# A change to a kernel

A Trainium2 kernel in Tile. Each change is traced through the code before it is run; then its result is given, and at the end why.

## The inputs

From the reference program:

~~~python
D_MODEL = 2048
BATCH = 1
SEQ = 256
DEPTH = 1
GRID_W = 64
HEAD_DIM = 128
NA_HEADS = 8
NA_WIDTH = NA_HEADS * HEAD_DIM
NA_WIN_ROWS = 8
NA_WIN_COLS = 16
DIFF_HEADS = 4
DIFF_QK_DIM = HEAD_DIM
DIFF_V_DIM = 2 * HEAD_DIM
DIFF_QK_WIDTH = DIFF_HEADS * 2 * DIFF_QK_DIM
DIFF_WIDTH = DIFF_HEADS * DIFF_V_DIM
MIX_WIDTH = NA_WIDTH + DIFF_WIDTH
IN_WIDTH = 3 * NA_WIDTH + 2 * DIFF_QK_WIDTH + DIFF_WIDTH
D_FF = -(-8 * D_MODEL // (3 * 256)) * 256
REL_BUCKETS = 32
REL_MAX_DIST = 128
Q_BLOCK = 128
LN_EPS = 1e-5
DEEPNORM_ALPHA = (2.0 * DEPTH) ** 0.25
DEEPNORM_BETA = (8.0 * DEPTH) ** -0.25
kernel_name = "hybrid_natten_diffattn_deepnorm_encoder"
_drawn_inputs = setup_inputs
def setup_inputs(seed: int = 0) -> dict:
    key = jax.random.key(seed)
    ks = jax.random.split(key, 20)
    f32 = jnp.float32
    beta = DEEPNORM_BETA
    col_scale = np.ones((IN_WIDTH,), dtype=np.float32)
    col_scale[2 * NA_WIDTH:3 * NA_WIDTH] = beta
    col_scale[IN_WIDTH - DIFF_WIDTH:] = beta
    w_in = jax.random.normal(ks[1], (DEPTH, D_MODEL, IN_WIDTH), f32) * (D_MODEL ** -0.5) * jnp.asarray(col_scale)
    return {
        'x': jax.random.normal(ks[0], (BATCH, SEQ, D_MODEL), f32),
        'ln_in_g': 1.0 + 0.02 * jax.random.normal(ks[2], (D_MODEL,), f32),
        'ln_in_b': 0.02 * jax.random.normal(ks[3], (D_MODEL,), f32),
        'w_in': w_in,
        'na_rpb': 0.1 * jax.random.normal(ks[4], (DEPTH, NA_HEADS, 2 * NA_WIN_ROWS - 1, 2 * NA_WIN_COLS - 1), f32),
        'lambda_q1': 0.1 * jax.random.normal(ks[5], (DEPTH, DIFF_QK_DIM), f32),
        'lambda_k1': 0.1 * jax.random.normal(ks[6], (DEPTH, DIFF_QK_DIM), f32),
        'lambda_q2': 0.1 * jax.random.normal(ks[7], (DEPTH, DIFF_QK_DIM), f32),
        'lambda_k2': 0.1 * jax.random.normal(ks[8], (DEPTH, DIFF_QK_DIM), f32),
        'diff_subln_g': 1.0 + 0.02 * jax.random.normal(ks[9], (DEPTH, DIFF_V_DIM), f32),
        'rel_bias_table': 0.1 * jax.random.normal(ks[10], (REL_BUCKETS, DIFF_HEADS), f32),
        'w_out': jax.random.normal(ks[11], (DEPTH, MIX_WIDTH, D_MODEL), f32) * (MIX_WIDTH ** -0.5) * beta,
        'ln1_g': 1.0 + 0.02 * jax.random.normal(ks[12], (DEPTH, D_MODEL), f32),
        'ln1_b': 0.02 * jax.random.normal(ks[13], (DEPTH, D_MODEL), f32),
        'w_gate': jax.random.normal(ks[14], (DEPTH, D_MODEL, D_FF), f32) * (D_MODEL ** -0.5) * beta,
        'w_up': jax.random.normal(ks[15], (DEPTH, D_MODEL, D_FF), f32) * (D_MODEL ** -0.5) * beta,
        'w_down': jax.random.normal(ks[16], (DEPTH, D_FF, D_MODEL), f32) * (D_FF ** -0.5) * beta,
        'ln2_g': 1.0 + 0.02 * jax.random.normal(ks[17], (DEPTH, D_MODEL), f32),
        'ln2_b': 0.02 * jax.random.normal(ks[18], (DEPTH, D_MODEL), f32),
    }
def setup_inputs(seed=0):
    import zlib
    import numpy as np
    out = dict(_drawn_inputs(seed))
    spreads = {}
    factors = {'na_rpb': 32.744,
     'lambda_k2': 7.165,
     'diff_subln_g': 22.679,
     'ln1_g': 7.96,
     'ln1_b': 7.7,
     'ln2_g': 7.858,
     'ln2_b': 8.027}
    for name, (base, spread) in spreads.items():
        noise = np.random.default_rng([zlib.crc32(name.encode()), seed]).standard_normal(out[name].shape)
        drawn = base * np.exp(spread * noise) if base else spread * noise
        out[name] = __import__('jax').numpy.asarray(drawn.astype(out[name].dtype))
    for name, factor in factors.items():
        out[name] = (out[name] * factor).astype(out[name].dtype)
    return out
~~~

## The kernel

This version passes the check below. Parts that the changes do not touch are left out, as marked.

~~~python
from contextlib import ExitStack
import numpy as np
import concourse.bass as bass
import concourse.tile as tile
from concourse import mybir
from concourse._compat import with_exitstack
F32 = mybir.dt.float32
F32R = mybir.dt.float32r
AF = mybir.ActivationFunctionType
ALU = mybir.AluOpType
AX = mybir.AxisListType
P = 128
S = 256
D = 2048
KT = D // P
# ... lines 16 to 35 left out
AGAIN = 3
# ... lines 37 to 52 left out
class Timed:
# ... lines 54 to 69 left out
        at = np.array([ap.offset % dims[0][0] if dims[0][0] > 0 else 0])
# ... lines 71 to 77 left out
    def note(self, name, op, outs, ins):
# ... lines 79 to 82 left out
        if op == "dma_start":
            dims = [c for _, c in list(outs[0].ap)]
            rows = np.prod(dims[:-1])
# ... lines 86 to 91 left out
        else:
            first = str(ins[0].dtype) if ins else ""
# ... lines 94 to 119 left out
class Banks:
# ... lines 121 to 126 left out
    def take(self):
        self.settle()
        t = self.pool.tile([P, 512], F32, tag="acc", name=self.nm("acc"))
        if self.count < 8:
            self.count += 1
        else:
            old = min(self.left, key=lambda b: self.nc.idle(b))
            self.left.remove(old)
            self.nc.follows(t, old)
        return t
    def side(self):
        t = self.take()
        self.passing.append(t)
        return t
    def give(self, t):
        self.left.append(t)
# ... lines 143 to 146 left out
class Side:
    def __init__(self, nc, banks):
        self.nc, self.banks = nc, banks
        self.tasks = []
    def add(self, gen, first=False):
        task = [None, gen]
        self.tasks.insert(0 if first else len(self.tasks), task)
# ... lines 154 to 162 left out
    def at(self, task):
        engine, aps = task[0]
        when = self.nc.ready(*aps)
        return max(when, self.banks.next_idle()) if engine == "pe" else when
    def elementwise(self, now, backlog):
        for _ in range(4):
# ... lines 169 to 179 left out
    def best(self):
        self.look()
        stages = [(self.at(t), i) for i, t in enumerate(self.tasks) if t[0] is not None and t[0][0] == "pe"]
# ... lines 183 to 190 left out
    def drain_until(self, cond):
        for _ in range(1000):
            self.look()
            if cond():
                return
            for task in list(self.tasks):
                if task[0] is not None:
                    self.advance(task)
                    break
        raise RuntimeError("side work does not end")
@with_exitstack
def layer_kernel(ctx: ExitStack, tc: tile.TileContext, A: dict, out: bass.AP):
    nc = Timed(tc.nc)
    ctx.enter_context(tc.manual_schedule())
    const = ctx.enter_context(tc.tile_pool(name="const", bufs=1))
    small = ctx.enter_context(tc.tile_pool(name="small", bufs=4))
    tmp = ctx.enter_context(tc.tile_pool(name="tmp", bufs=2))
    slab = ctx.enter_context(tc.tile_pool(name="slab", bufs=SLOTS))
    dram = ctx.enter_context(tc.tile_pool(name="dram", bufs=1, space=bass.MemoryType.DRAM))
    ps = ctx.enter_context(tc.tile_pool(name="ps", bufs=8, space=bass.MemoryType.PSUM))
    uid = [0]
    def nm(s):
        uid[0] += 1
        return f"{s}_{uid[0]}"
    taken, left_over = [], []
    def slot(shape, dt=F32):
        t = slab.tile(shape, dt, tag="slab", name=nm("sl"))
        if len(taken) + len(left_over) >= SLOTS and left_over:
            old = min(left_over, key=lambda x: nc.idle(x))
            left_over.remove(old)
            nc.follows(t, old)
        taken.append(t)
        return t
    def room():
        return SLOTS - len(taken)
    def leave(*tiles):
        for t in tiles:
            taken.remove(t)
            left_over.append(t)
    uses = {}
    def used(key, n, *tiles):
        uses[key] = uses.get(key, 0) + 1
        if uses[key] == n:
            leave(*tiles)
    rings = {}
    def ring(tag, bufs, shape=(P, 2, S), dt=F32):
        tiles = rings.setdefault(tag, [])
        tiles.append(tmp.tile(list(shape), dt, tag=tag, name=nm(tag), bufs=bufs))
        if len(tiles) > bufs:
            nc.follows(tiles[-1], tiles[-1 - bufs])
        return tiles[-1]
    banks = Banks(nc, ps, nm)
    bank, acc_bank = banks.side, banks.take
    h = [[slot([P, 1024]) for _ in range(2)] for _ in range(2)]
    def chunk(ts, c):
        return ts[c // 2][:, (c % 2) * 512 : (c % 2) * 512 + 512]
    def load_x(t):
        for c in range(4):
            nc.sync.dma_start(chunk(h[t], c), A["x"][0, t * P : (t + 1) * P, c * 512 : (c + 1) * 512])
    def bcast_vec(ap):
        ts = [slot([P, 1024]) for _ in range(2)]
        for i in range(2):
            nc.gpsimd.dma_start(ts[i], ap[:, i * 1024 : (i + 1) * 1024].to_broadcast([P, 1024]))
        return ts
    units = []
    def add_group(name, ks, srcs, lhs, seven=None):
        for i, k in enumerate(ks):
            un = dict(group=name, k=k, first=i == 0, last=i == len(ks) - 1, srcs=srcs, lhs=lhs)
            un["pairs"] = seven is not None
            un["seven"] = un["pairs"] and k // 2 in seven
            units.append(un)
    W_IN = A["w_in"][0]
    W_OUT = A["w_out"][0]
    W_G = A["w_gate"][0]
    W_U = A["w_up"][0]
    W_D = A["w_down"][0]
    hT, mixT, h1T, mid = {}, {}, {}, {}
    for name, off in (("dq", 3072), ("dk", 4096), ("dv", 5120), ("nq", 0), ("nk", 1024), ("nv", 2048)):
        add_group(name, range(KT), [W_IN[:, off : off + 1024]], hT)
    for n in range(2):
        add_group(("o", n), list(range(8, 16)) + list(range(8)), [W_OUT[:, n * 1024 : (n + 1) * 1024]], mixT)
    def add_f(c):
        add_group(("f", c), range(KT), [W_G[:, c * 512 : (c + 1) * 512], W_U[:, c * 512 : (c + 1) * 512]], h1T)
    add_f(NFC - 1)
    for j in range(NSG):
        for name, w in (("g", W_G), ("u", W_U)):
            add_group((name, j), range(KT), [w[:, j * 1024 : (j + 1) * 1024]], h1T, SEVEN)
    for c in range(2 * NSG, NFC - 1):
        add_f(c)
    for n in range(2):
        ks = range(KF) if n == 0 else [k + i for k in range(KF - 2, -1, -2) for i in range(2)]
        add_group(("d", n), ks, [W_D[:, n * 1024 : (n + 1) * 1024]], mid, SEVEN_D[n])
    U = len(units)
    raw, wh, wl = {}, {}, {}
    h_d = dram.tile([2 * P, D], F32, name="h_d")
    mid_d = dram.tile([NFC * P, 1024], F32, name="mid_d")
    def splits_mid(u):
        g, k = units[u]["group"], units[u]["k"]
        return g == ("d", 0) and k % 4 == 0 or g == ("d", 1) and k % 4 == 2 and k // 4 < AGAIN
    def load(u):
# ... lines 291 to 301 stand in the diff
        if splits_mid(u):
            c = un["k"] // 4
            side.drain_until(lambda: have.get(("mid whole", c), 0) == 2)
            mid_whole[c] = slot([P, 2, 4, P])
            nc.sync.dma_start(mid_whole[c], mid_d[c * P : (c + 1) * P, :])
        elif un["group"] == ("d", 1) and un["seven"] and un["k"] % 2 == 0 and un["k"] // 4 >= AGAIN:
            i = un["k"] // 2
            mid_pair[i] = slot([P, 2, 2, P])
            nc.sync.dma_start(
                mid_pair[i],
                mid_d[i // 2 * P : (i // 2 + 1) * P, :].rearrange("p (a b) -> p a b", b=512)[
                    :, :, i % 2 * 256 : (i % 2 + 1) * 256
                ],
            )
        r = slot([P, 1024])
        raw[u] = r
        k, srcs = units[u]["k"], units[u]["srcs"]
        w = 1024 // len(srcs)
        for i, src in enumerate(srcs):
            nc.sync.dma_start(r[:, i * w : (i + 1) * w], src[k * P : (k + 1) * P, :])
    def split_hi(u):
        wh[u] = slot([P, 1024], F32R)
        nc.scalar.activation(wh[u], raw[u], AF.Copy)
    def split_lo(u):
        wl[u] = slot([P, 1024], F32R)
        nc.vector.tensor_tensor(wl[u], raw[u], wh[u].bitcast(F32), op=ALU.subtract)
    acc = {}
    def tokens(x, t):
        return x[:, t] if len(x.shape) == 3 else x[:, t * P : (t + 1) * P]
    def mm_step(t, u):
        un = units[u]
        if un["first"]:
            acc[t] = [acc_bank() for _ in range(2)]
        a0, a1 = acc[t]
        xh, xl = un["lhs"][un["k"]]
        xh, xl = tokens(xh, t), tokens(xl, t)
        st, sp = un["first"], un["last"]
# ... lines 339 to 345 left out
        if t == 1:
            leave(hi, lo)
            g, k = un["group"], un["k"]
            if k % 4 == 3:
                if g == "nv":
                    leave(*hT_tiles[k // 4])
                elif g == ("o", 1):
                    leave(*mixT_tiles[k // 4])
    def mm_step32(t, u, lhs):
        un = units[u]
        if un["first"]:
            acc[t] = [acc_bank() for _ in range(2)]
        for i, a in enumerate(acc[t]):
            nc.tensor.matmul(
                a, lhs[un["k"]], raw[u][:, i * 512 : (i + 1) * 512], start=un["first"], stop=un["last"]
            )
    FFN = 8 * KT
    SG = FFN + KT
    SE = SG + 2 * NSG * KT
    WARM = 14
    NF0 = 8
    NF1 = 8
    L1 = 5
    L2 = 8
    R0 = 3
    R1 = 8
    AHEAD = 7
    AHEAD_S = 24
    AHEAD_N = 14
    NPRE = 7
    NPRE_S = 8
    KEPT = 6
    stats, mv, rstd = {}, {}, {}
    def ln_chunk(key, c, src):
        if key not in stats:
            stats[key] = small.tile([P, 4, 6], F32, tag="stats", name=nm("stats"))
        nc.vector.bn_stats(stats[key][:, c, :], src)
    def rsqrt(dst, src, mul, post=None):
        nc.gpsimd.tensor_scalar(dst, src, mul, EPS, op0=ALU.mult, op1=ALU.add)
        w = dst.shape[1]
        nc.gpsimd.tensor_tensor(dst, dst, mhalf if w == 1 else mhalf.to_broadcast([P, w]), op=ALU.pow)
        if post is not None:
            nc.gpsimd.tensor_scalar(dst, dst, post, 0.0, op0=ALU.mult, op1=ALU.add)
    def ln_end(key):
        mv[key] = small.tile([P, 2], F32, tag="mv", name=nm("mv"))
        nc.vector.bn_aggr(mv[key], stats[key])
        rstd[key] = small.tile([P, 1], F32, tag="rstd", name=nm("rstd"))
        rsqrt(rstd[key], mv[key][:, 1:2], 1.0)
    def ln_scale(key, y, g):
# ... lines 395 to 400 stand in the diff
        tiles[j] = (hi, lo)
        for i in range(4):
            store[4 * j + i] = (hi[:, i, :], lo[:, i, :])
    def pe_transpose4(nat):
        bk = bank()
        for i in range(4):
            nc.tensor.transpose(out=bk[:, i * P : (i + 1) * P], in_=nat[:, i * P : (i + 1) * P], identity=ident)
        return bk
    side = Side(nc, banks)
    have = {}
    hT_tiles, h1T_tiles, mid_tiles, mixT_tiles = {}, {}, {}, {}
    def evac_T(bk, hi, lo, t):
        bv = bk.rearrange("p (a b) -> p a b", b=P)
        hs, ls = hi[:, :, t * P : (t + 1) * P], lo[:, :, t * P : (t + 1) * P]
# ... lines 415 to 433 stand in the diff
            bk = pe_transpose4(chunk(h[t], c))
            if key == "1":
# ... lines 436 to 466 stand in the diff
            yield None
        yield "act", [f]
        nc.scalar.activation(hi, f, AF.Copy)
# ... lines 470 to 484 stand in the diff
            nc.vector.tensor_tensor(f[:, 0], cd[:, 0], ab[:, 0], op=ALU.subtract)
            nc.vector.tensor_tensor(f[:, 3], cd[:, 0], cd[:, 1], op=ALU.subtract)
            nc.vector.tensor_tensor(f[:, 1], cd[:, 1], f[:, 0], op=ALU.subtract)
            nc.vector.tensor_tensor(f[:, 2], ab[:, 1], f[:, 1], op=ALU.subtract)
        else:
# ... lines 490 to 496 stand in the diff
            form_slots.append(parts)
        elif len(halves) % 2 == 0:
            halves.append(slot([P, 2, 2, 2, P], F32R))
            form_slots.append(halves[-1])
            parts = halves[-1][:, 0]
        else:
            parts = halves[-1][:, 1]
            halves.append(None)
        yield "act", [f]
        nc.scalar.activation(parts[:, 0], f, AF.Copy)
# ... lines 507 to 521 stand in the diff
    load(0)
    load(1)
    load_x(1)
    for u in range(2, NPRE):
        load(u)
    mhalf = const.tile([P, 1], F32, name="mhalf")
    nc.gpsimd.memset(mhalf, -0.5)
    bk = bank()
# ... lines 530 to 574 stand in the diff
    rel = const.tile([32, DF_H], F32, name="rel")
    subg = const.tile([P, 2], F32, name="subg")
    nlam = const.tile([P, 1], F32, name="nlam")
    t5 = []
    def setup():
        onehot = slot([32, 512])
        nc.gpsimd.dma_start(onehot, A["c_onehot"])
        nc.gpsimd.dma_start(rel, A["rel_bias_table"])
        lv = slot([P, 4, P])
        for i, n in enumerate(("lambda_q1", "lambda_k1", "lambda_q2", "lambda_k2")):
            nc.gpsimd.dma_start(lv[:, i, :], A[n].to_broadcast([P, P]))
        with nc.allow_non_contiguous_dma(reason="256 scalars"):
            nc.gpsimd.dma_start(subg, A["diff_subln_g"].rearrange("o (j p) -> p (o j)", p=P))
        nc.gpsimd.dma_start(cap, A["c_cap"])
        yield "pe", [rel, onehot]
        bk = bank()
        nc.tensor.matmul(bk[:DF_H, :], rel, onehot, start=True, stop=True)
        diag = small.tile([DF_H, 512], F32, tag="diag", name="diag", bufs=1)
        nc.vector.tensor_copy(diag, bk[:DF_H, :])
        leave(onehot)
        diag_d = dram.tile([DF_H, 512], F32, name="diag_d")
        nc.gpsimd.dma_start(diag_d, diag)
        yield "dve", [diag]
        for qt in range(2):
            t5.append(slot([P, DF_H, S]))
            nc.gpsimd.dma_start(
                t5[qt],
                bass.AP(tensor=diag_d.tensor, offset=diag_d.offset + qt * P, ap=[[1, P], [512, DF_H], [1, S]]),
            )
        lp = small.tile([P, 2, P], F32, tag="lp", name="lp", bufs=1)
        nc.vector.tensor_tensor(lp, lv[:, 0:4:2, :], lv[:, 1:4:2, :], op=ALU.mult)
        leave(lv)
        ls = const.tile([P, 2], F32, name="ls")
# ... lines 608 to 611 left out
        nc.vector.tensor_tensor(nlam, ls[:, 1:2], ls[:, 0:1], op=ALU.subtract)
        nc.vector.tensor_scalar(nlam, nlam, -LAM_INIT, None, op0=ALU.add)
        have["setup"] = 1
    qk = {}
    vt = {}
    def split_out(dst, src):
        hi, lo = dst
        nc.scalar.activation(hi, src, AF.Copy)
        nc.vector.tensor_tensor(lo, src, hi.bitcast(F32), op=ALU.subtract)
# ... lines 621 to 625 left out
    def cut(parts, *index):
        return tuple(x[index] for x in parts)
    def qk_side(name, t, nat):
        for n in range(2):
            if (name, n) not in qk:
                qk[name, n] = (slot([P, 4, S], F32R), slot([P, 4, S], F32R))
            src = nat[:, n * 512 : (n + 1) * 512]
            yield "pe", [src]
            bk = pe_transpose4(src)
            cols = slice(t * P, (t + 1) * P)
            split_out(cut(qk[name, n], ALL, ALL, cols), bk.rearrange("p (a b) -> p a b", b=P))
            have[name] = have.get(name, 0) + 1
        leave(nat)
    def heads(name, hm):
        return cut(qk[name, hm // 4], ALL, hm % 4, ALL)
    def softmax(s, bk, bias, sums):
        mx = small.tile([P, 2], F32, tag="mx", name=nm("mx"), bufs=8)
        for i in range(2):
            nc.vector.tensor_tensor_reduce(
                out=s[:, i, :],
                in0=bk[:, i * S : (i + 1) * S],
                in1=bias[i],
                scale=1.0,
                scalar=-3.0e38,
                op0=ALU.add,
# ... lines 651 to 653 left out
        nc.vector.tensor_scalar(mx, mx, -1.0, None, op0=ALU.mult)
        yield "act", [mx]
        for i in range(2):
            nc.scalar.activation(s[:, i, :], s[:, i, :], AF.Exp, bias=mx[:, i : i + 1], accum_out=sums[:, i : i + 1])
        yield "dve", [s, sums]
        nc.vector.reciprocal(sums, sums)
    def probs_T(blocks, dsts):
        bk = bank()
        for kt in range(2):
            for qt in range(2):
                nc.tensor.transpose(
                    out=bk[:, kt * S + qt * P : kt * S + (qt + 1) * P],
                    in_=blocks[qt][:, kt * P : (kt + 1) * P],
                    identity=ident,
                )
        for kt in range(2):
            split_out(dsts[kt], bk[:, kt * S : (kt + 1) * S])
    free = dict(s=4, o=2, nb=2)
    def take(what, n):
        while free[what] < n:
            yield None
        free[what] -= n
    def diff_head(hd):
        while have.get("dq", 0) < 4 or have.get("dk", 0) < 4 or "setup" not in have:
            yield None
        yield from take("s", 2)
        w = []
        for qt in range(2):
            yield "pe", [x for n in ("dq", "dk") for m in range(2) for x in heads(n, 2 * hd + m)]
            bk = bank()
            for m in range(2):
                mm3(
                    bk[:, m * S : (m + 1) * S],
                    cut(heads("dq", 2 * hd + m), ALL, slice(qt * P, (qt + 1) * P)),
                    heads("dk", 2 * hd + m),
                )
            s = ring("s", 4)
            r = small.tile([P, 2], F32, tag="sums", name=nm("sums"), bufs=8)
            yield from softmax(s, bk, [t5[qt][:, hd, ::-1]] * 2, r)
            nc.vector.tensor_tensor(r[:, 1:2], r[:, 1:2], nlam, op=ALU.mult)
            nc.vector.tensor_scalar(s[:, 1, :], s[:, 1, :], r[:, 1:2], None, op0=ALU.mult)
            nc.vector.scalar_tensor_tensor(s[:, 0, :], s[:, 0, :], r[:, 0:1], s[:, 1, :], op0=ALU.mult, op1=ALU.add)
# ... lines 696 to 699 left out
        free["s"] += 2
        while "dv" not in have or have["dv"] < 2:
            yield None
        yield from take("o", 1)
        yield "pe", [*pt[0], *pt[1], *vt["dv", 0], *vt["dv", 1]]
        bk = bank()
        for qt in range(2):
            for kt in range(2):
                mm3(
                    bk[:, qt * S : (qt + 1) * S],
                    cut(pt[kt], ALL, slice(qt * P, (qt + 1) * P)),
                    cut(vt["dv", kt], ALL, slice(hd * S, (hd + 1) * S)),
# ... lines 712 to 714 left out
        for n in ("dq", "dk"):
            used((n, hd // 2), 2, *qk[n, hd // 2])
        used("dv", DF_H, *vt["dv", 0], *vt["dv", 1], *t5)
        o = ring("o", 2)
        ms = small.tile([P, 2], F32, tag="ms", name=nm("ms"))
        for qt in range(2):
            nc.scalar.activation(o[:, qt, :], bk[:, qt * S : (qt + 1) * S], AF.Square, accum_out=ms[:, qt : qt + 1])
        rs = small.tile([P, 2], F32, tag="rs", name=nm("rs"))
        rsqrt(rs, ms, 1.0 / S, 1.0 - LAM_INIT)
        for qt in range(2):
            nc.vector.tensor_scalar(o[:, qt, :], bk[:, qt * S : (qt + 1) * S], rs[:, qt : qt + 1], None, op0=ALU.mult)
        yield "pe", [o]
        bk = bank()
        for half in range(2):
            for qt in range(2):
                nc.tensor.transpose(
                    out=bk[:, half * S + qt * P : half * S + (qt + 1) * P],
                    in_=o[:, qt, half * P : (half + 1) * P],
                    identity=ident,
# ... lines 734 to 738 left out
        for half in range(2):
            i = 2 * (hd % 2) + half
            src = bk[:, half * S : (half + 1) * S]
            nc.scalar.activation(hi[:, i, :], src, AF.Copy, scale=subg[:, half : half + 1])
            nc.vector.scalar_tensor_tensor(
                lo[:, i, :], src, subg[:, half : half + 1], hi[:, i, :].bitcast(F32), op0=ALU.mult, op1=ALU.subtract
            )
            have["mix", 8 + 2 * hd + half] = 1
        free["o"] += 1
    rpb = A["na_rpb"]
    def na_bias(hd):
        nb = ring("nb", 2)
# ... lines 751 to 760 left out
    def na_head(hd):
        yield from take("nb", 1)
        yield "pool", []
        nb = na_bias(hd)
# ... lines 765 to 778 left out
        bk = bank()
# ... lines 780 to 796 left out
        bk = bank()
# ... lines 798 to 818 left out
        bk = pe_transpose4(m)
# ... lines 820 to 847 left out
    def seven_parts(u):
# ... lines 849 to 867 left out
        def t24():
            s["u"] = slot([P, 2, 512])
            nc.vector.tensor_tensor(s["u"][:, 0], s["t"][:, 0], r2[:, 512:], op=ALU.add)
            nc.vector.tensor_tensor(s["u"][:, 1], s["u"][:, 0], r2[:, :512], op=ALU.add)
            used(("t", u), 2, s["t"])
            used(("r2", u), 2, r2)
        def hi24():
            s[2], s[4] = slot([P, 2, 512], F32R), slot([P, 2, 512], F32R)
            nc.scalar.activation(s[2], s["u"], AF.Copy)
        def lo24():
            nc.vector.tensor_tensor(s[4], s["u"], s[2].bitcast(F32), op=ALU.subtract)
            leave(s["u"])
        def lo2():
            split_lo(u + 1)
            used(("r2", u), 2, r2)
# ... lines 883 to 897 left out
    def add_mid_split(u, parts):
        c, n = units[u]["k"] // 4, len(parts)
        parts += [
# ... lines 901 to 903 left out
    def add_mid_sums(u, parts):
        i = units[u]["k"] // 2
        c = i // 2
        first = units[u]["group"][1] == 0 or c < AGAIN
        x = mid_whole[c][:, :, i % 2 * 2 : i % 2 * 2 + 2] if first else mid_pair[i]
        n = len(parts)
        def total():
            f = parts[n]["f"] = slot([P, 4, P])
            nc.vector.tensor_tensor(f[:, 0], x[:, 1, 0], x[:, 0, 0], op=ALU.subtract)
            nc.vector.tensor_tensor(f[:, 3], x[:, 1, 0], x[:, 1, 1], op=ALU.subtract)
            nc.vector.tensor_tensor(f[:, 1], x[:, 1, 1], f[:, 0], op=ALU.subtract)
            nc.vector.tensor_tensor(f[:, 2], x[:, 0, 1], f[:, 1], op=ALU.subtract)
            if first:
                used_mid(c)
            else:
                leave(mid_pair[i])
        def hi():
            form_tiles[u] = slot([P, 2, 4, P], F32R)
            nc.scalar.activation(form_tiles[u][:, 0], parts[n]["f"], AF.Copy)
        def lo():
            g = form_tiles[u]
            nc.vector.tensor_tensor(g[:, 1], parts[n]["f"], g[:, 0].bitcast(F32), op=ALU.subtract)
            leave(parts[n]["f"])
            forms[u] = [(g[:, 0, m, :], g[:, 1, m, :]) for m in range(4)]
            have["forms", u] = 1
        parts += [
            op("dve", total, lambda: [x], (), True, 1),
            op("act", hi, lambda: [parts[n]["f"]], (n,), True, 1),
            op("dve", lo, lambda: [form_tiles[u][:, 0]], (n + 1,), True),
        ]
    def w_block(u, row, col):
        cols = slice(col * 512, col * 512 + 512)
        return wh[u + row][:, cols], wl[u + row][:, cols]
    def is_down(u):
        return units[u]["group"][0] == "d" and isinstance(units[u]["group"], tuple)
# ... lines 939 to 986 left out
    def take_product(u, n):
        m, x, w = products(u)[n]
        name = units[u]["group"]
        start, left, over = order_of[u, n]
        if start:
            q[m] = acc_bank()
# ... lines 993 to 997 left out
        if over:
            k = units[u]["k"]
            s = sums.get(u)
            leave(*([wh[u], wl[u]] if s is None else [s["b11"], s["hi"], s["lo"], s[2], s[4]]), wh[u + 1], wl[u + 1])
            if u == SE - 2:
                leave(*[x for c in range(4) for x in h1T_tiles[c]], *form_slots)
            if is_down(u):
                if u in form_tiles:
                    leave(form_tiles[u])
                if name[1] == 1 and k % 4 == 0 or name[1] == 0 and k % 4 == 2 and k // 4 < AGAIN:
                    leave(*mid_tiles.pop(k // 4))
                    have["mid 1", k // 4] = 1
                    have.pop(("mid", k // 4, 0))
# ... lines 1011 to 1014 left out
    def ffn_ends(name, left, m):
        stop = m not in left
        if not any(x in left for x in (1, 6, 7)) and 1 in q:
            e = slot([P, 2, 512])
            nc.scalar.copy(e[:, 0], q[1])
            nc.vector.tensor_tensor(e[:, 1], q[6], e[:, 0], op=ALU.subtract)
            vw = slot([P, 2, 512])
            nc.vector.tensor_tensor(vw[:, 0], q[7], e[:, 1], op=ALU.add)
            part["tiles"] = e, vw
            part["q1"], part["v"], part["vw"], part["w"] = e[:, 0], e[:, 1], vw[:, 0], vw[:, 1]
            for x in (1, 6, 7):
                banks.give(q.pop(x))
        if stop and m == 2:
            block_end(name, 0, 0, q[2], part["q1"], ALU.add)
            banks.give(q.pop(2))
        elif stop and m == 3:
            nc.vector.tensor_tensor(part["w"], q[3], part["v"], op=ALU.add)
            banks.give(q.pop(3))
        elif stop and m == 5:
            block_end(name, 0, 1, q[5], part["w"], ALU.add)
            block_end(name, 1, 1, q[5], part["vw"], ALU.add)
            banks.give(q.pop(5))
        elif stop and m == 4:
            block_end(name, 1, 0, q[4], part["vw"], ALU.subtract)
            leave(*part["tiles"])
            banks.give(q.pop(4))
    def down_ends(n, left, m):
        def y(t, half):
            return chunk(h[t], 2 * n + half)
        def into(t, half, a, op, last=False):
            nc.vector.tensor_tensor(y(t, half), y(t, half), a, op=op)
            if last:
                ln_chunk(("2", t), 2 * n + half, y(t, half))
# ... lines 1048 to 1053 stand in the diff
            scaled_into(0, 0, q[1], ALU.add)
            for t, half, op in ((0, 1, ALU.add), (1, 1, ALU.add), (1, 0, ALU.subtract)):
                scaled_into(t, half, e[:, 1], op)
            leave(e)
            into(0, 1, q[5], ALU.add)
            into(1, 1, q[5], ALU.add)
            into(1, 1, q[7], ALU.add)
            into(1, 0, q[7], ALU.subtract)
            for x in (1, 5, 6, 7):
                banks.give(q.pop(x))
        if m not in left and m in (2, 3, 4, 8):
            t, half = {2: (0, 0), 3: (0, 1), 4: (1, 0), 8: (1, 1)}[m]
            into(t, half, q[m], ALU.add, True)
            banks.give(q.pop(m))
            if n == 1 and m == 3:
                side.add(finish())
    def block_end(name, t, half, a, b, op):
        if name[0] == "g":
            y = gate[t, half] = ring("s", 4, (P, 512))
            nc.vector.tensor_tensor(y, a, b, op=op)
            nc.scalar.activation(y, y, AF.Silu)
        else:
            y, m = ring("o", 2, (P, 512)), gate[t, half]
            nc.vector.tensor_tensor(y, a, b, op=op)
            nc.vector.tensor_tensor(m, m, y, op=ALU.mult)
            side.add(mid_side(2 * name[1] + half, t, m))
    ln1 = {}
    ln2 = {}
    def group_end(t, name):
        a = acc.pop(t)
        group_out(t, name, a)
        for x in a:
            banks.give(x)
    def group_out(t, name, a):
        if name in ("dq", "dk", "nq", "nk"):
            nat = slot([P, 1024])
            sc = QSCALE if name[1] == "q" else 1.0
            nc.scalar.activation(nat[:, :512], a[0], AF.Copy, scale=sc)
            nc.vector.tensor_scalar(nat[:, 512:], a[1], sc, None, op0=ALU.mult)
            side.add(qk_side(name, t, nat), first=True)
            if t == 1 and name == "dk":
                for hd in range(DF_H):
                    side.add(diff_head(hd))
            if t == 1 and name == "nq":
                for hd in range(NA_H):
                    side.add(na_head(hd))
        elif name in ("dv", "nv"):
            vt[name, t] = (slot([P, 1024], F32R), slot([P, 1024], F32R))
            for i in range(2):
                split_out(cut(vt[name, t], ALL, slice(i * 512, (i + 1) * 512)), a[i])
# ... lines 1104 to 1119 stand in the diff
            nc.scalar.activation(m, a[0], AF.Silu)
            nc.vector.tensor_tensor(m, m, a[1], op=ALU.mult)
            side.add(mid_side(c, t, m))
    def store(t, c):
        nc.sync.dma_start(out[0, t * P : (t + 1) * P, c * 512 : (c + 1) * 512], chunk(h[t], c))
    def finish():
        key = ("2", 0)
        ln_end(key)
        for c in range(4):
            y = chunk(h[0], c)
            ln_scale(key, y, chunk(ln2["g"], c))
            ln_shift(key, y, chunk(ln2["b"], c))
            store(0, c)
            yield "dve", []
    def last_finish():
        key = ("2", 1)
        by_pe = [acc_bank() for _ in range(2)]
        for c, bk in enumerate(by_pe):
            nc.tensor.matmul(bk, ident, chunk(ln2["b"], c), start=True, stop=False)
        ln_end(key)
        rows = small.tile([P, P], F32, tag="rows", name="rows", bufs=1)
        nc.scalar.activation(rows, ident, AF.Copy, scale=rstd[key])
        for c, bk in enumerate(by_pe):
            y, z = chunk(h[1], c), chunk(h[1], 2 + c)
            ln_scale(key, y, chunk(ln2["g"], c))
            nc.tensor.matmul(bk, rows, y, start=False, stop=True)
            nc.scalar.copy(y, bk)
            ln_scale(key, z, chunk(ln2["g"], 2 + c))
            ln_shift(key, z, chunk(ln2["b"], 2 + c))
            store(1, 2 + c)
            store(1, c)
    def wanted(t, u, whole):
        g, k = units[u]["group"], units[u]["k"]
# ... lines 1153 to 1156 left out
        return "in" if u < FFN else "1", "whole" if whole else t, k // 4
    def possible(t, u, whole):
        return wanted(t, u, whole) in have
    def need(t, u, whole=False):
        side.drain_until(lambda: possible(t, u, whole))
    def steps():
        t1 = 0
        for u in range(SG):
            f = u < NF0 or FFN <= u < FFN + NF1
# ... lines 1166 to 1168 left out
            if u < FFN - 40:
                behind = max(1, NF0 - (u - NF0) // R0)
            elif u < FFN:
# ... lines 1172 to 1174 left out
            while t1 <= u - behind:
# ... lines 1176 to 1178 left out
        for u in range(SG, U, 2):
            ns = range(4 if u >= U - L2 else len(products(u)))
            if units[u]["group"] == ("d", 0) and units[u]["k"] < WAITING and not units[u]["seven"]:
                later += [(u, n) for n in ns[6:]]
                ns = ns[:6]
            elif later:
                yield from later
# ... lines 1186 to 1188 left out
    def last_steps():
        side.drain_until(lambda: not side.tasks)
# ... lines 1191 to 1195 left out
    def lhs_whole(u):
        return whole["in" if u < FFN else "1"]
# ... lines 1198 to 1209 left out
    def next_part(coming, near, now):
        for p in coming:
            parts = prepare(*p)
            for o in parts:
                if o["done"] or not all(parts[i]["done"] for i in o["after"]):
# ... lines 1215 to 1221 left out
    class Step:
        def __init__(self, *what):
            if len(what) == 2:
# ... lines 1225 to 1227 left out
                self.parts = [(self.u, True)] if seven else [(self.u, False), (self.u + 1, False)]
            else:
                self.t, self.u, self.f = what
                self.kind, self.top = "whole" if self.f else "tile", self.u
                self.parts = [] if self.f else [(self.u, False)]
        def load(self):
            nonlocal loaded
            until = self.top + (NPRE_S if self.kind == "product" else NPRE)
            while loaded <= until and (loaded <= self.top + 3 or self.kind != "product" or room() > KEPT + 2):
                load(loaded)
                loaded += 1
        def possible(self):
            if self.kind == "product":
                k = units[self.u]["k"]
                if is_down(self.u):
                    return ("mid", k // 4, 0) in have and (
                        8 in q or self.n < 6 or units[self.u]["seven"] or not side.tasks
                    )
                return ("forms", k // 2) in have and all(("1", t, k // 4) in have for t in range(2))
            return possible(self.t, self.u, self.f)
        def finish_parts(self):
            for p in self.parts:
# ... lines 1250 to 1253 left out
        def operands(self):
            self.finish_parts()
            side.drain_until(self.possible)
            if self.kind == "product":
                _, x, w = products(self.u)[self.n]
                return [*x(), *w()]
            un = units[self.u]
            if self.f:
                return [raw[self.u], lhs_whole(self.u)[un["k"]]]
            t = self.t
            return [wh[self.u], wl[self.u], *(tokens(x, t) for x in un["lhs"][un["k"]])]
        def emit(self):
# ... lines 1266 to 1272 left out
            if units[self.u]["last"]:
                group_end(self.t, units[self.u]["group"])
# ... lines 1275 to 1278 left out
    ]:
        streams.setdefault(units[u]["group"], []).append((u, n, products(u)[n][0]))
    for stream in streams.values():
        for i, (u, n, m) in enumerate(stream):
# ... lines 1283 to 1289 left out
    for i, step in enumerate(order):
# ... lines 1291 to 1298 left out
        for _ in range(8):
# ... lines 1300 to 1348 left out
~~~

## The check

Each version is built for the chip and then run in the instruction-level simulator with its race detector on. The run must end, and the outputs must be finite and agree with the reference within bounds. A version can fail by a data race, a semaphore race, a deadlock, NaN or inf, wrong values, a read of memory that it has not written, or a refusal by the build. The simulator fills memory that was never written with NaN and refuses most reads of bytes that still belong to an earlier tile. Tile gives a tile its slot at its first write; tiles of one tag take their slots in the order in which the code first writes them, while other ready work may be reordered; a deadlock over slots is found when the kernel is built.

## Change 1, to the kernel above

~~~diff
--- before.py
+++ after.py
@@ -291,11 +291,14 @@
         if u >= U:
             return
         un = units[u]
-        if un["group"] == ("d", 0) and un["k"] == 24:
+        if (un["group"], un["k"]) in (("nv", 12), (("o", 0), 4)):
+            load_affine("in", int(un["group"] != "nv"))
+        if (un["group"], un["k"]) in ((("d", 0), 24), (("d", 1), 32)):
+            i = un["group"][1]
             for t in range(2):
-                h[t] = [slot([P, 1024]) for _ in range(2)]
-                for i in range(2):
-                    nc.sync.dma_start(h[t][i], h_d[t * P : (t + 1) * P, i * 1024 : (i + 1) * 1024])
+                h[t][i] = slot([P, 1024])
+                nc.sync.dma_start(h[t][i], h_d[t * P : (t + 1) * P, i * 1024 : (i + 1) * 1024])
+            load_affine("1", i)
         if un["group"] == ("d", 1) and un["k"] == KF // 2:
             ln2["g"] = bcast_vec(A["ln2_g"])
             ln2["b"] = bcast_vec(A["ln2_b"])
@@ -395,6 +398,8 @@
         nc.vector.scalar_tensor_tensor(y, y, mv[key][:, 0:1], g, op0=ALU.subtract, op1=ALU.mult)
     def ln_shift(key, y, b):
         nc.vector.scalar_tensor_tensor(y, y, rstd[key], b, op0=ALU.mult, op1=ALU.add)
+    def ln_plain(key, y):
+        nc.vector.tensor_scalar(y, y, mv[key][:, 0:1], rstd[key], op0=ALU.subtract, op1=ALU.mult)
     def new_T(store, tiles, j):
         hi = slot([P, 4, S], F32R)
         lo = slot([P, 4, S], F32R)
@@ -415,19 +420,16 @@
         nc.scalar.activation(hs, bv, AF.Copy)
         nc.vector.tensor_tensor(ls, bv, hs.bitcast(F32), op=ALU.subtract)
     whole = {"in": {}, "1": {}}
-    def ln_side(key, t, g, b, store, tiles, n_whole):
+    def ln_side(key, t, store, tiles, n_whole):
         def apply():
             for c in range(4):
-                ln_scale((key, t), chunk(h[t], c), chunk(g, c))
-                ln_shift((key, t), chunk(h[t], c), chunk(b, c))
+                ln_plain((key, t), chunk(h[t], c))
                 have[key, t, c, "norm"] = 1
                 yield "dve", []
         side.add(apply(), first=True)
         for c in range(4):
             while (key, t, c, "norm") not in have:
                 yield None
-            if t == 1 and c % 2:
-                leave(g[c // 2], b[c // 2])
             yield "pe", [chunk(h[t], c)]
             if c not in tiles:
                 new_T(store, tiles, c)
@@ -436,31 +438,45 @@
                 nc.gpsimd.dma_start(h_d[t * P : (t + 1) * P, c * 512 : (c + 1) * 512], chunk(h[t], c))
                 if c % 2:
                     leave(h[t][c // 2])
-                if c not in hF:
-                    hF[c] = slot([P, 4, S])
-                f = hF[c][:, :, t * P : (t + 1) * P]
-                nc.scalar.copy(f, bk.rearrange("p (a b) -> p a b", b=P))
-                have["hF", c] = have.get(("hF", c), 0) + 1
-                if t == 0 and 4 * c < n_whole:
-                    for i in range(4):
-                        whole[key][4 * c + i] = f[:, i, :]
-                    have[key, "whole", c] = 1
-                side.add(part_split(key, t, c, f, tiles[c], t == 0 and 4 * c < n_whole))
-                if t == 1:
-                    for i in range(2):
-                        side.add(more_forms(2 * c + i))
-            elif t == 0 and 4 * c < n_whole:
-                f = ring("nb", 2, (P, 4, P))
-                nc.scalar.copy(f, bk.rearrange("p (a b) -> p a b", b=P))
+            if (key, c) not in hF:
+                hF[key, c] = slot([P, 4, S])
+            f = hF[key, c][:, :, t * P : (t + 1) * P]
+            for i in range(4):
+                src = bk[:, i * P : (i + 1) * P]
+                g, b = (gbT[:, j : j + 1] for j in (GB[key] + 4 * c + i, GB[key] + KT + 4 * c + i))
+                if i % 2 == 0:
+                    nc.scalar.activation(f[:, i, :], src, AF.Identity, bias=b, scale=g)
+                else:
+                    nc.vector.tensor_scalar(f[:, i, :], src, g, b, op0=ALU.mult, op1=ALU.add)
+            have["hF", key, c] = have.get(("hF", key, c), 0) + 1
+            if t == 0 and 4 * c < n_whole:
                 for i in range(4):
                     whole[key][4 * c + i] = f[:, i, :]
                 have[key, "whole", c] = 1
-                side.add(whole_split(key, c, f, tiles[c]))
-            else:
-                evac_T(bk, *tiles[c], t)
-                have[key, t, c] = 1
-    def whole_split(key, c, f, parts):
-        return part_split(key, 0, c, f, parts, True)
+            side.add(part_split(key, t, c, f, tiles[c], t == 0 and 4 * c < n_whole))
+            if key == "1" and t == 1:
+                for i in range(2):
+                    side.add(more_forms(2 * c + i))
+    GB = {"in": 0, "1": 2 * KT}
+    affine = {}
+    def load_affine(key, i):
+        affine[key, i] = [slot([P, 1024]) for _ in range(2)]
+        for x, n in zip(affine[key, i], ("g", "b")):
+            src = A[f"ln_in_{n}" if key == "in" else f"ln1_{n}"][:, i * 1024 : (i + 1) * 1024]
+            nc.gpsimd.dma_start(x, src.to_broadcast([P, 1024]))
+        side.add(affine_side(key, i))
+    def affine_side(key, i):
+        g, b = affine[key, i]
+        for t in range(2):
+            for c in range(2):
+                y = h[t][i][:, c * 512 : (c + 1) * 512]
+                cols = slice(c * 512, (c + 1) * 512)
+                yield "dve", [y, g]
+                nc.vector.tensor_tensor(y, y, g[:, cols], op=ALU.mult)
+                yield "dve", [b]
+                nc.vector.tensor_tensor(y, y, b[:, cols], op=ALU.add)
+        leave(g, b)
+        have["rows", key, i] = 1
     def part_split(key, t, c, f, parts, late):
         hi, lo = (x[:, :, t * P : (t + 1) * P] for x in parts)
         while late and (key, 1, 3) not in have:
@@ -470,15 +486,15 @@
         yield "dve", [hi]
         nc.vector.tensor_tensor(lo, f, hi.bitcast(F32), op=ALU.subtract)
         have[key, t, c] = 1
-        if key == "1":
-            used(("hF", c), 4, hF[c])
+        used(("hF", key, c), 2 if key == "in" else 4, hF[key, c])
     hF, forms, halves, form_slots = {}, {}, [], []
     def more_forms(i):
         c, k = i // 2, 2 * (i % 2)
-        while have.get(("hF", c), 0) < 2:
+        while have.get(("hF", "1", c), 0) < 2:
             yield None
-        yield "dve", [hF[c]]
-        ab, cd = hF[c][:, k : k + 2, :P], hF[c][:, k : k + 2, P:]
+        yield from take("s", 1)
+        yield "dve", [hF["1", c]]
+        ab, cd = hF["1", c][:, k : k + 2, :P], hF["1", c][:, k : k + 2, P:]
         if i in SEVEN:
             n = 4
             f = ring("s", 4, (P, 4, P))
@@ -490,7 +506,7 @@
             n = 2
             f = ring("s", 4, (P, 4, P))
             nc.vector.tensor_tensor(f[:, :2], ab, cd, op=ALU.subtract)
-        used(("hF", c), 4, hF[c])
+        used(("hF", "1", c), 4, hF["1", c])
         f = f[:, :n]
         if n == 4:
             parts = slot([P, 2, n, P], F32R)
@@ -507,15 +523,16 @@
         yield "dve", [parts]
         nc.vector.tensor_tensor(parts[:, 1], f, parts[:, 0].bitcast(F32), op=ALU.subtract)
         forms[i] = [(parts[:, 0, m, :], parts[:, 1, m, :]) for m in range(n)]
+        free["s"] += 1
         have["forms", i] = 1
     warm = ring("s", 4, (P, 512), mybir.dt.bfloat16)
     nc.vector.memset(warm, 0.0)
     tiny = const.tile([P, 1], F32, name="tiny")
     nc.scalar.activation(tiny, warm[:, :1], AF.Identity)
-    gbrow = ring("nb", 2, (P, 512))
-    nc.gpsimd.memset(gbrow, 0.0)
-    for i, n in enumerate(("ln_in_g", "ln_in_b")):
-        nc.scalar.dma_start(gbrow[i * 4 : (i + 1) * 4, :], A[n].rearrange("o (c n) -> (o c) n", n=512))
+    vrow = ring("nb", 2, (P, P))
+    for i, n in enumerate(("ln_in_g", "ln_in_b", "ln1_g", "ln1_b")):
+        nc.scalar.dma_start(vrow[i * KT : (i + 1) * KT, :], A[n].rearrange("o (c n) -> (o c) n", n=P))
+    gbT = const.tile([P, 4 * KT], F32, name="gbT")
     ident = const.tile([P, P], F32, name="ident")
     nc.scalar.dma_start(ident, A["c_ident"])
     load_x(0)
@@ -530,45 +547,21 @@
     for i in range(WARM):
         nc.tensor.matmul(bk, warm[:, :P], warm, start=True, stop=True)
     nc.clock["pe"] *= 2
-    gbh = ring("o", 2, (P, 512), F32R)
-    gbl = ring("o", 2, (P, 512), F32R)
-    nc.scalar.activation(gbh, gbrow, AF.Copy)
-    pick = const.tile([P, 8], F32R, name="pick")
-    nc.scalar.activation(pick, ident[:, :8], AF.Copy)
-    g_in = [slot([P, 1024]) for _ in range(2)]
-    b_in = [slot([P, 1024]) for _ in range(2)]
-    rows = {}
-    def spread(i):
-        rows[i] = acc_bank()
-        p = pick[:, i : i + 1].to_broadcast([P, P])
-        nc.tensor.matmul(rows[i], p, gbh, start=True, stop=False)
-        nc.tensor.matmul(rows[i], p, gbl, start=False, stop=True)
-    def spread_end(i):
-        nc.scalar.copy(chunk(g_in if i < 4 else b_in, i % 4), rows[i])
-        banks.give(rows.pop(i))
-    ln_chunk(("in", 0), 0, chunk(h[0], 0))
-    nc.vector.tensor_tensor(gbl, gbrow, gbh.bitcast(F32), op=ALU.subtract)
-    for c in range(1, 4):
+    for c in range(4):
         ln_chunk(("in", 0), c, chunk(h[0], c))
     ln_end(("in", 0))
-    for c in range(3):
-        spread(c)
-        spread(4 + c)
-    for i in (0, 4, 1, 5, 2, 6):
-        spread_end(i)
-    spread(3)
-    spread(7)
-    side.add(ln_side("in", 0, g_in, b_in, hT, hT_tiles, NF0))
+    bk = bank()
+    nc.tensor.transpose(out=bk[:, : 4 * KT], in_=vrow[: 4 * KT, :], identity=ident[: 4 * KT, : 4 * KT])
+    nc.scalar.copy(gbT, bk[:, : 4 * KT])
+    side.add(ln_side("in", 0, hT, hT_tiles, NF0))
     side.look()
-    spread_end(3)
-    spread_end(7)
     def ln_in_second():
         for i in range(4):
             yield "dve", [chunk(h[1], i)]
             ln_chunk(("in", 1), i, chunk(h[1], i))
         ln_end(("in", 1))
         yield "dve", [mv["in", 1]]
-        yield from ln_side("in", 1, g_in, b_in, hT, hT_tiles, NF0)
+        yield from ln_side("in", 1, hT, hT_tiles, NF0)
         side.add(setup())
     side.add(ln_in_second())
     cap = const.tile([P, S], F32, name="cap")
@@ -1048,6 +1041,7 @@
         def scaled_into(t, half, a, op):
             nc.vector.scalar_tensor_tensor(y(t, half), y(t, half), ALPHA, a, op0=ALU.mult, op1=op)
         if not any(x in left for x in (1, 5, 6, 7)) and 1 in q:
+            side.drain_until(lambda: ("rows", "1", n) in have)
             e = slot([P, 2, 512])
             nc.scalar.copy(e[:, 0], q[1])
             nc.vector.tensor_tensor(e[:, 1], q[6], e[:, 0], op=ALU.subtract)
@@ -1104,16 +1098,14 @@
             have[name] = have.get(name, 0) + 1
         elif name[0] == "o":
             n = name[1]
+            side.drain_until(lambda: ("rows", "in", n) in have)
             for i in range(2):
                 y = chunk(h[t], 2 * n + i)
                 nc.vector.scalar_tensor_tensor(y, y, ALPHA, a[i], op0=ALU.mult, op1=ALU.add)
                 ln_chunk(("1", t), 2 * n + i, y)
-            if n == 0 and t == 1:
-                ln1["g"] = bcast_vec(A["ln1_g"])
-                ln1["b"] = bcast_vec(A["ln1_b"])
             if n == 1:
                 ln_end(("1", t))
-                side.add(ln_side("1", t, ln1["g"], ln1["b"], h1T, h1T_tiles, NF1), first=True)
+                side.add(ln_side("1", t, h1T, h1T_tiles, NF1), first=True)
         elif name[0] == "f":
             c = name[1]
             m = ring("s", 4, (P, 512))
~~~

### Trace

1. The diff, hunk by hunk.
- `load`: bcast loads of `ln_in` at ("nv",12) and (("o",0),4). `h[t][i]` is reloaded per half at (("d",0),24) and (("d",1),32), with `ln1` rows. Tag "slab".
- `ln_plain`: new DVE `tensor_scalar` on `h`.
- `ln_side`: gain and shift move behind the transpose, into `hF[key, c]`, for both keys. `load_affine` and `affine_side` are new.
- `part_split`, `more_forms`: new keys, and `take("s", 1)` with its give-back.
- Prologue: `vrow` (ring "nb"), `gbT` (const) and one transpose replace `gbrow`, `gbh`, `gbl`, `pick`, `spread`.
- `down_ends`, `group_out`: `drain_until` on ("rows", key, n); the `ln1` broadcasts go.

2. Prologue operands. Are the bytes of `vrow` that get read all written? KT = 16. The four DMAs fill rows 0-15, 16-31, 32-47 and 48-63, each from 2048 values cut into 16 runs of 128. The transpose reads `vrow[: 4 * KT, :]`, which is rows 0-63, so the dropped memset is not missed. Input [64,128] with identity [64,64] gives [128,64], matching `bk[:, : 4 * KT]`: 256 bytes in one bank. `ident` is loaded on the scalar queue before use, and `nc.scalar.copy(gbT, ...)` comes before any `ln_side` step. Closed.

3. Indices of `gbT`. Column j holds row j of `vrow`, and partition p holds feature 128*(j mod 16)+p of that vector.
- Key "in", c=0, i=0: g column 0, b column 16.
- Key "in", c=3, i=3: 15 and 31.
- Key "1", c=0, i=0: 32 and 48.
- Key "1", c=2, i=1: 41 and 57.
- Key "1", c=3, i=3: 47 and 63.

The source order is ln_in_g, ln_in_b, ln1_g, ln1_b, so these match. The transposed block `bk[:, i * P ...]` has feature 512c+128i+p on partition p, the same feature. Closed.

4. Legality. The ScalarE `activation(..., AF.Identity, bias=b, scale=g)` takes [P,1] SBUF pointers and a PSUM source, computing scale*in+bias as the Trainium skill's ScalarE page gives it. The DVE `tensor_scalar` has one PSUM tensor and two fp32 pointers of equal dtype. Both write fp32 to SBUF. ScalarE and DVE read one bank in turn, and a same-bank pair on two engines is serialised. `ln_plain` computes (y - mean) * rstd in one DVE op from `mv` and `rstd`, both written by `ln_end`. Closed.

5. Is a side bank read after it may be handed out? In `ln_side` no visible yield stands between `pe_transpose4` and the four reads of `bk`. The `slot` call takes no bank. In the prologue the warm bank is followed by a second `bank()`, after the warm matmuls are issued and with no later reader. The removed `acc_bank` calls had their own `banks.give`, which is removed too. Balanced.

6. Does the residual get gain and shift exactly once, in the right half?
- `int(un["group"] != "nv")` gives 0 at nv and 1 at ("o",0).
- `affine_side` walks t=0,1 and c=0,1 over `h[t][i]`, multiplying by `g[:, cols]` and adding `b[:, cols]`.
- `group_out` for ("o", n) uses `chunk(h[t], 2 * n + i)`, which is `h[t][n]`, after draining on ("rows","in",n).
- nv 12 loads before ("o",0) ends; ("o",0),4 is the 13th unit of that group and loads before ("o",1) ends. The awaited task always exists.

Could the affine op run before the transposes read plain `h`? All `hT` chunks are needed by dq, several groups before nv. Closed.

7. The "1" side. `h_d` receives the plain `h`, before any ln1 gain. KF = 44. ("d",0),24 restores `h[t][0]`. ("d",1) runs 42,43,40,41,..., so k=32 is its 11th unit. `down_ends(0)` touches only `chunk(h[t], 0..1)`, so the old `h[t][1]` is not read there. `down_ends(1)` reads chunks 2 and 3 after the reload. The drain stands before the first `scaled_into`, so ALPHA*(z*g+b) is formed before products are added. `finish` and `last_finish` read `h` later still. Closed.

8. Can the drain stall? `affine_side` never yields None, so `drain_until` always has a task to advance. At the end of ("o",0), tasks ahead of it are heads, whose outputs the o products needed already. In the down phase the test `8 in q or self.n < 6 or ... or not side.tasks` can wait for the side tasks. `drain_until(self.possible)` runs them out, and `affine_side` needs no bank. Closed.

9. Counts. `used(("hF", key, c), 2 if key == "in" else 4, ...)`: "in" has two `part_split` calls (t=0, t=1); "1" has two splits and two `more_forms`, under the same key ("hF","1",c). `have` is written as ("hF", key, c) and read as ("hF","1",c). The late t=0 splits wait for ("in",1,3), set by the t=1, c=3 split, which has late False. No cycle.

10. `hF["in", c]` also feeds `whole["in"]`. Is the slot left before the last fp32 step of t=0 is emitted? Steps u=0..7 read it. The leave needs the late split, after all of token block 1 has been normalised, transposed and split. If side work gets there early, harm still needs a reuse, which starts only at `len(taken) + len(left_over) >= SLOTS`. Slots by u=7, without the weight split tiles: h 4, raw about 15, hT 8, hF 4, and setup's four (`onehot`, `lv`, two `t5`) give about 35. The value of SLOTS is left out. This is a residual risk, not a shown fault; key "1" already used the same release rule.

11. Ring "s". `more_forms` takes one of four, and its last read of `f` is the subtract before `free["s"] += 1`. Each diff head returns its two in `free["s"] += 2`, and each NA head and each `more_forms` its one in `free["s"] += 1`, so the wait ends. `take` and `free` are bound before any such generator runs. This lowers the number of simultaneous holders. Ring "nb" sees one early `vrow`, read once, and no longer holds the whole tiles.

12. Slab pressure. Early: four `g_in`/`b_in` slots go and four `hF` slots come. Around nv and o: two slots from nv 12 and two from ("o",0),4, while the four `ln1` slots at the end of ("o",0) are gone. At ("d",0),24: h 2 + affine 2, against h 4 before. ("d",1),32 adds 4 in turn, after an affine pair has been released. The risky window is the nv pair, held while heads live; the full total cannot be formed without SLOTS. Const grows by 256 - 32 = 224 bytes per partition, which is small.

13. Weighing. No operand, index, name or ordering fault is found. The riskiest new access is the fp32 whole read of `hF["in", c]` against its release. It is held by `while late and (key, 1, 3) not in have`. The next risk is slot exhaustion near nv 12, a build deadlock if it occurred. The forecast is a pass.

Verdict before the run: it passes the check (chance of passing: 77 in 100).

### Result

The version passed the check. It also gave the right result on a Trainium2 chip.

## Why change 1 passed

A near version deadlocked:

~~~text
DeadlockException: Deadlock detected!
Tile s_682_3665 (needed by I-3666, InstTensorTensor from kernel.py::43) is waiting for a slot of tag 's' of pool 'tmp' (bufs=4); all of that tag's slots are held by s_672_3621, s_674_3627, s_679_3657, s_681_3663.
If the tiles on a line above must be live at the same time, raise bufs= for their tag or give some of them another tag.
  line 1335, in kernel: with _tile.TileContext(nc) as tc:
~~~

From that version to this one:

~~~diff
--- before.py
+++ after.py
@@ -493,4 +493,5 @@
         while have.get(("hF", "1", c), 0) < 2:
             yield None
+        yield from take("s", 1)
         yield "dve", [hF["1", c]]
         ab, cd = hF["1", c][:, k : k + 2, :P], hF["1", c][:, k : k + 2, P:]
@@ -523,4 +524,5 @@
         nc.vector.tensor_tensor(parts[:, 1], f, parts[:, 0].bitcast(F32), op=ALU.subtract)
         forms[i] = [(parts[:, 0, m, :], parts[:, 1, m, :]) for m in range(n)]
+        free["s"] += 1
         have["forms", i] = 1
     warm = ring("s", 4, (P, 512), mybir.dt.bfloat16)
~~~

The easiest place to break is tag "s", with four slots. `more_forms` writes `f = ring("s", 4, (P, 4, P))`, then yields before the Copy and again before the subtract that last reads `f`. Eight such tasks are added (`for i in range(2)`, four values of c). If a fifth "s" tile is first written while the last readers of four earlier ones are still behind it in the emitted order of the same engine, no slot ever comes free.

The near version's message shows exactly that: `s_682_3665`, needed by an InstTensorTensor, waits while `s_672_3621`, `s_674_3627`, `s_679_3657` and `s_681_3663` hold all four slots. The message names no generator. Likely the waiting tile and at least some holders are `f` tiles, since the only differing lines are `yield from take("s", 1)` and `free["s"] += 1` in `more_forms`. With them each task reserves one of `free = dict(s=4, ...)` before the ring write and returns it after the subtract is emitted, so at most four are between those points. The rule comes from the message and the code.

The kernel before change 1 had no such take. No printed line protected it there; likely its emission order did, which this change altered by new copies and splits.

The trace in hindsight. The forecast was right. Step 11 decided it: it follows the take, the last read of `f` and the give-back, though it never says that a fifth live "s" tile would deadlock, and step 13 ranks the `hF` release and slab space above it.

Recounted: 64 rows of `vrow`; `gbT` columns 41 and 57; KF = 44 with k=32 as 11th unit; ("o",0),4 as 13th; 224 bytes of const growth; two and four uses of `hF`.

Steps 10 and 12 rested on the left-out value of SLOTS and on an approximate count of 35. The result settles those slab doubts for this build, and the chip run gave the right values.

To carry over. When generators hold a ring tile across yields and a change alters when they are emitted, count how many can hold that tag at once against its bufs; where nothing else bounds that number, check that each reserves before its first write and returns after its last read, or raise bufs or give some of them another tag.
